# A change to a kernel

A Trainium2 kernel in Tile. Each change is traced through the code before it is run; then its result is given, and at the end why.

## The reference

~~~python
import math
import jax, jax.numpy as jnp
from jax import lax
import numpy as np
D_MODEL = 1024
BATCH = 1
SEQ = 1024
DEPTH = 2
N_A = DEPTH // 2
N_B = DEPTH - N_A
EXPAND = 2
A_WIDTH = EXPAND * D_MODEL
POOL_WINDOWS = (2, 4, 8, 16)
N_POOL_GROUPS = len(POOL_WINDOWS)
GROUP_WIDTH = A_WIDTH // N_POOL_GROUPS
HEAD_DIM = 64
N_HEADS = D_MODEL // HEAD_DIM
N_KV_HEADS = max(1, N_HEADS // 8)
GQA_GROUPS = N_HEADS // N_KV_HEADS
B_WIDTH = N_HEADS * HEAD_DIM
WINDOW = 128
BLOCK = 128
N_BUCKETS = 32
MAX_DISTANCE = 128
EPS = 1e-6
NEG_INF = -1e30
kernel_name = "yoco_pool_swa_sink_hybrid"
def rmsnorm(x, g):
    xf = x.astype(jnp.float32)
    y = xf * lax.rsqrt(jnp.mean(xf * xf, axis=-1, keepdims=True) + EPS)
    return y.astype(x.dtype) * g
def modulate(h, shift, scale):
    return h * (1 + scale[:, None, :]) + shift[:, None, :]
def t5_causal_buckets():
    i = np.arange(BLOCK)[:, None]
    j = np.arange(2 * BLOCK)[None, :]
    n = np.maximum(i + BLOCK - j, 0)
    max_exact = N_BUCKETS // 2
    large = max_exact + (np.log(np.maximum(n, 1) / max_exact) / math.log(MAX_DISTANCE / max_exact)
                         * (N_BUCKETS - max_exact)).astype(np.int32)
    large = np.minimum(large, N_BUCKETS - 1)
    return np.where(n < max_exact, n, large).astype(np.int32)
def band_mask(n_blocks):
    i = jnp.arange(BLOCK)[:, None]
    j = jnp.arange(2 * BLOCK)[None, :]
    rel = i + BLOCK - j
    band = (rel >= 0) & (rel < WINDOW)
    blk = jnp.arange(n_blocks)[:, None, None]
    return band[None] & ((blk > 0) | (j[None] >= BLOCK))
def causal_multiscale_pool(u):
    S = u.shape[1]
    uf = u.astype(jnp.float32)
    csp = jnp.pad(jnp.cumsum(uf, axis=1), ((0, 0), (1, 0), (0, 0)))
    t = jnp.arange(S)
    outs = []
    for g, w in enumerate(POOL_WINDOWS):
        c_g = csp[..., g * GROUP_WIDTH:(g + 1) * GROUP_WIDTH]
        upper = c_g[:, 1:]
        lower = jnp.pad(c_g, ((0, 0), (w, 0), (0, 0)))[:, 1:S + 1]
        count = jnp.minimum(t + 1, w).astype(jnp.float32)[None, :, None]
        outs.append((upper - lower) / count)
    return (jnp.concatenate(outs, axis=-1) - uf).astype(u.dtype)
def pool_mixer(h, w_in, w_group, scale, w_out):
    B, S, _ = h.shape
    u, z = jnp.split(h @ w_in, 2, axis=-1)
    p = causal_multiscale_pool(u).reshape(B, S, N_POOL_GROUPS, GROUP_WIDTH)
    y = jnp.einsum('bsgc,gcd->bsgd', p, w_group).reshape(B, S, A_WIDTH) * scale
    return (y * jax.nn.silu(z)) @ w_out
def shared_kv_blocks(x, c_act, kv_norm_g, kv_ada_w, kv_ada_b, w_kv):
    B, S, _ = x.shape
    nb = S // BLOCK
    shift, scale = jnp.split(c_act @ kv_ada_w + kv_ada_b, 2, axis=-1)
    hk = modulate(rmsnorm(x, kv_norm_g), shift, scale)
    kv = (hk @ w_kv).reshape(B, S, 2, N_KV_HEADS, HEAD_DIM)
    k, v = kv[:, :, 0], kv[:, :, 1]
    def to_band(t):
        prev = jnp.pad(t, ((0, 0), (BLOCK, 0), (0, 0), (0, 0)))[:, :S]
        prev = prev.reshape(B, nb, BLOCK, N_KV_HEADS, HEAD_DIM)
        cur = t.reshape(B, nb, BLOCK, N_KV_HEADS, HEAD_DIM)
        return jnp.concatenate([prev, cur], axis=2).transpose(1, 0, 2, 3, 4)
    return to_band(k), to_band(v)
def swa_sink_mixer(h, kb, vb, pos_bias, mask, w_in, sinks, w_out):
    B, S, _ = h.shape
    nb = S // BLOCK
    q, z = jnp.split(h @ w_in, 2, axis=-1)
    q = q * (HEAD_DIM ** -0.5)
    qb = q.reshape(B, nb, BLOCK, N_KV_HEADS, GQA_GROUPS, HEAD_DIM).transpose(1, 0, 2, 3, 4, 5)
    sink = sinks.astype(jnp.float32).reshape(N_KV_HEADS, GQA_GROUPS)[None, :, :, None, None]
    def block_fn(args):
        qn, kn, vn, mn = args
        s = jnp.einsum('bqhgd,bkhd->bhgqk', qn, kn).astype(jnp.float32) + pos_bias
        s = jnp.where(mn[None, None, None], s, NEG_INF)
        m = jnp.maximum(jnp.max(s, axis=-1, keepdims=True), sink)
        p = jnp.exp(s - m)
        p = p / (jnp.sum(p, axis=-1, keepdims=True) + jnp.exp(sink - m))
        return jnp.einsum('bhgqk,bkhd->bqhgd', p.astype(vn.dtype), vn)
    o = lax.map(block_fn, (qb, kb, vb, mask))
    o = o.transpose(1, 0, 2, 3, 4, 5).reshape(B, S, B_WIDTH)
    return (o * jax.nn.silu(z)) @ w_out
def setup_inputs(seed: int = 0) -> dict:
    key = jax.random.key(seed)
    ks = jax.random.split(key, 18)
    D, E, GW = D_MODEL, A_WIDTH, GROUP_WIDTH
    nrm = jax.random.normal
    f32 = jnp.float32
    return {
        "x": nrm(ks[0], (BATCH, SEQ, D), f32),
        "c": nrm(ks[1], (BATCH, D), f32),
        "norm_g": 1.0 + 0.05 * nrm(ks[2], (DEPTH, D), f32),
        "ada_w": 0.5 * D ** -0.5 * nrm(ks[3], (DEPTH, D, 3 * D), f32),
        "ada_b": 0.02 * nrm(ks[4], (DEPTH, 3 * D), f32),
        "a_w_in": D ** -0.5 * nrm(ks[5], (N_A, D, 2 * E), f32),
        "a_w_group": GW ** -0.5 * nrm(ks[6], (N_A, N_POOL_GROUPS, GW, GW), f32),
        "a_scale": 1.0 + 0.1 * nrm(ks[7], (N_A, E), f32),
        "a_w_out": E ** -0.5 * nrm(ks[8], (N_A, E, D), f32),
        "kv_norm_g": 1.0 + 0.05 * nrm(ks[9], (D,), f32),
        "kv_ada_w": 0.5 * D ** -0.5 * nrm(ks[10], (D, 2 * D), f32),
        "kv_ada_b": 0.02 * nrm(ks[11], (2 * D,), f32),
        "w_kv": D ** -0.5 * nrm(ks[12], (D, 2 * N_KV_HEADS * HEAD_DIM), f32),
        "b_w_in": D ** -0.5 * nrm(ks[13], (N_B, D, 2 * B_WIDTH), f32),
        "b_sinks": 0.5 * nrm(ks[14], (N_B, N_HEADS), f32),
        "b_w_out": B_WIDTH ** -0.5 * nrm(ks[15], (N_B, B_WIDTH, D), f32),
        "rel_bias": 0.5 * nrm(ks[16], (N_BUCKETS, N_HEADS), f32),
        "final_g": 1.0 + 0.05 * nrm(ks[17], (D,), f32),
    }
def reference(x, c, norm_g, ada_w, ada_b, a_w_in, a_w_group, a_scale, a_w_out,
              kv_norm_g, kv_ada_w, kv_ada_b, w_kv, b_w_in, b_sinks, b_w_out,
              rel_bias, final_g):
    S = x.shape[1]
    nb = S // BLOCK
    c_act = jax.nn.silu(c)
    buckets = t5_causal_buckets()
    pos_bias = rel_bias[buckets].astype(jnp.float32).transpose(2, 0, 1)
    pos_bias = pos_bias.reshape(N_KV_HEADS, GQA_GROUPS, BLOCK, 2 * BLOCK)[None]
    mask = band_mask(nb)
    kb = vb = None
    for l in range(DEPTH):
        shift, scale, gate = jnp.split(c_act @ ada_w[l] + ada_b[l], 3, axis=-1)
        if l < N_A:
            h = modulate(rmsnorm(x, norm_g[l]), shift, scale)
            y = pool_mixer(h, a_w_in[l], a_w_group[l], a_scale[l], a_w_out[l])
        else:
            if l == N_A:
                kb, vb = shared_kv_blocks(x, c_act, kv_norm_g, kv_ada_w, kv_ada_b, w_kv)
            j = l - N_A
            h = modulate(rmsnorm(x, norm_g[l]), shift, scale)
            y = swa_sink_mixer(h, kb, vb, pos_bias, mask, b_w_in[j], b_sinks[j], b_w_out[j])
        x = x + gate[:, None, :] * y
    return rmsnorm(x, final_g)
_drawn_inputs = setup_inputs
def setup_inputs(seed=0):
    import zlib
    import numpy as np
    out = dict(_drawn_inputs(seed))
    spreads = {}
    factors = {'norm_g': 3.9,
     'ada_b': 3.756,
     'a_scale': 2.896,
     'kv_norm_g': 8.0,
     'kv_ada_b': 8.0,
     'b_sinks': 64.0,
     'rel_bias': 3.267}
    for name, (base, spread) in spreads.items():
        noise = np.random.default_rng([zlib.crc32(name.encode()), seed]).standard_normal(out[name].shape)
        drawn = base * np.exp(spread * noise) if base else spread * noise
        out[name] = __import__('jax').numpy.asarray(drawn.astype(out[name].dtype))
    for name, factor in factors.items():
        out[name] = (out[name] * factor).astype(out[name].dtype)
    return out
~~~

## The kernel

This version passes the check below. Parts that the changes do not touch are left out, as marked.

~~~python
from contextlib import ExitStack
import sys
import numpy as np
from einops import rearrange as _rearrange
import concourse.bacc as _bacc
import concourse.bass as bass
import concourse.tile as _tile
from concourse import mybir
from concourse.bass_utils import run_bass_kernel_spmd as _run
from concourse.masks import make_identity
from concourse._compat import with_exitstack
F32 = mybir.dt.float32
# ... lines 13 to 16 left out
P = 128
D = 1024
T = 1024
H = 512
KT = D // P
WINDOWS = (2, 4, 8, 16)
EPS = 1e-6
NEG = -1e30
PAD = 16
C_ADAB, C_NG, C_KVB, C_KVG, C_ASC, C_FG, C_SINK = 0, 48, 64, 80, 88, 104, 112
NPACK = 128
LAGS = (6.2, 8.0)
GAPS = (6.9, 6.9, 6.6, 6.6, 6.6, 6.6, 6.6, 6.6)
FIRST = 3.2
PREP = (2.6, 4.0, 2.5)
# ... lines 32 to 41 stand in the diff
def lies(t):
    return t.rearrange("p (b c) -> p b c", b=2)
def apart(t):
    return t.rearrange("p (c b) -> p b c", b=2)
def moving(t):
    return t.rearrange("p (b c) -> p c b", b=2)
def lies_by_block(t):
    return t.rearrange("p (a b c) -> p a b c", b=2, c=P // 2)
def apart_by_block(t):
# ... lines 51 to 62 left out
PE, ACT, DVE, POOL, SP = ENGINES.values()
LAG = {PE: 0.25, ACT: 0.15, DVE: 0.12, POOL: 0.12, SP: 0.0}
class Tile:
    def __init__(self, home, steps, on):
        self.home, self.steps, self.on = home, steps, on
    def cut(self, on, name, *args, **kw):
        return Tile(self.home, (*self.steps, (name, args, kw)), on)
    def __getitem__(self, i):
        first, *rest = i if isinstance(i, tuple) else (i,)
        if self.on.shape[0] == 4 and first != slice(None):
            a, b, _ = first.indices(P)
            first = slice(a // 32, -(-b // 32))
        return self.cut(self.on[(first, *rest)], "__getitem__", i)
    def rearrange(self, how, **kw):
        return self.cut(_rearrange(self.on, how, **kw), "rearrange", how, **kw)
    def bitcast(self, dtype):
        return self.cut(self.on, "bitcast", dtype)
    def unsqueeze(self, i):
        return self.cut(np.expand_dims(self.on, i), "unsqueeze", i)
# ... lines 82 to 85 left out
        for name, args, kw in self.steps:
# ... lines 87 to 95 left out
        self.on = np.arange(rows * int(np.prod(shape[1:]))).reshape(rows, *shape[1:])
        self.ring = pool.rings.setdefault(kw["tag"], []) if "tag" in kw else None
        self.bufs = kw.get("bufs", pool.bufs)
# ... lines 99 to 127 left out
        self.work, self.pool, self.bufs, self.rings = work, pool, bufs, {}
    def tile(self, shape, dtype, **kw):
        home = Home(self, shape, dtype, kw)
        if not self.work.noting:
            home.place()
            home.real()
        return Tile(home, (), home.on)
# ... lines 135 to 144 left out
        self.at, self.engine, self.length, self.kb, self.f = at, engine, length, kb, f
        self.due, self.lag = due, LAG[engine]
        self.needs, self.next, self.held, self.done, self.ready = set(), [], False, None, 0.0
class Work:
# ... lines 149 to 159 left out
    def add(self, engine, name, frame, f, args, kw):
        self.count += 1
        line, file = frame.f_lineno, frame.f_code.co_filename
        outs = [kw["out"] if "out" in kw else args[0], kw.get("accum_out")]
        tiles = [a for a in (*args, *kw.values()) if isinstance(a, Tile)]
# ... lines 165 to 173 left out
        n.tiles = tiles
# ... lines 175 to 184 left out
def cost(engine, name, out, tiles, op):
    n = out.columns() if isinstance(out, Tile) else 0
    more = "scalar_tensor" in name or len(tiles) > 2 and engine == ACT
# ... lines 188 to 203 left out
def in_list(notes, begin):
# ... lines 205 to 230 left out
    def sooner(n, now):
        late = max(0.0, free[PE] - queue[-1].want) if queue else 0.0
# ... lines 233 to 247 left out
    for _ in notes:
# ... lines 249 to 264 left out
        (queue.pop() if n.engine == PE else waiting[n.engine].remove(n))
# ... lines 266 to 272 left out
        for m in n.next:
            left[m] -= 1
            m.ready = max(m.ready, n.done + (n.lag if m.engine != n.engine else 0.0))
            if not left[m] and m.engine != PE:
                waiting[m.engine].append(m)
    return sorted(notes, key=lambda n: (n.begin, n.at))
@with_exitstack
def trunk(ctx, tc, xT, x_again, c, pack, ada_first, ada_rest, wu0_in, wg0_in, wa, wg, wao, wkv,
# ... lines 281 to 283 left out
    def pool(name, bufs, on=ctx, **kw):
        return Pool(nc, on.enter_context(tc.tile_pool(name=name, bufs=bufs, **kw)), bufs)
# ... lines 286 to 288 left out
    hp = pool("hpool", 8)
    sp = pool("small", 2)
# ... lines 291 to 293 left out
    def bank(tag):
        return pp.tile([P, H], F32, tag=tag, name="ps_" + tag, bufs=BANKS[tag])
# ... lines 296 to 300 left out
    def half(q):
        return slice(q * H, (q + 1) * H)
    pk = cp.tile([P, NPACK], F32, name="pk")
    xt, xk = [], []
    def new_x():
        xt[:] = [xp.tile([P, 2, T], F32, tag="x", name="x", bufs=4) for _ in range(KT // 2)]
        xk[:] = [xt[k // 2][:, k % 2, :] for k in range(KT)]
# ... lines 308 to 332 left out
    def split_w(raw):
        wh = wp.tile([P, 1024], F32R, tag="wh", name="wh")
        nc.scalar.copy(out=wh, in_=raw)
        wl = wp.tile([P, 1024], F32R, tag="wl", name="wl")
        nc.vector.tensor_sub(out=wl, in0=raw, in1=wh.bitcast(F32))
        return wh, wl
    def fetch(*srcs):
        r = []
        for src in srcs:
            r.append(wp.tile([P, 1024], F32, tag="raw", name="raw"))
            nc.sync.dma_start(r[-1], src)
        return r
    def load_w(src):
        return split_w(*fetch(src))
    kept_w, turns = {}, [0]
    def keep(key, hi, lo, queue=nc.sync):
        kept_w[key] = [kp.tile([P, 1024], F32, name="kw") for _ in range(2)]
        for dst, src in zip(kept_w[key], (hi, lo)):
            queue.dma_start(dst, src.bitcast(F32))
# ... lines 352 to 355 left out
    def rstd_stats(sq, n, more=None):
# ... lines 357 to 377 left out
            sqh[q] = sp.tile([P, H], F32, tag="xn", name="sqh", bufs=5)
            nc.scalar.activation(sqh[q], xs, AF.Square)
        else:
            sq_t[n, q] = sp.tile([P, H], F32, tag="xn", name="sq", bufs=5)
            nc.scalar.activation(sq_t[n, q], xs, AF.Square)
    def square_a(n, q, add=None):
        if n:
            (add or nc.vector).tensor_add(out=sqh[q], in0=sqh[q], in1=sq_t.pop((n, q)))
    def square_add(n, q, add=None):
        square_s(n, q)
        square_a(n, q, add)
    def dense_mm(ps, w, off, acts, k, n):
        lh, ll = w[0][:, off + k * P:off + (k + 1) * P], w[1][:, off + k * P:off + (k + 1) * P]
        mm(ps, lh, acts(k, 0), start=k == 0, stop=False)
        mm(ps, lh, acts(k, 1), start=False, stop=False)
        mm(ps, ll, acts(k, 0), start=False, stop=k == n - 1)
    def passes(ps, w, off, acts, n, start=True, stop=True):
        ks = list(range(n)) if isinstance(n, int) else n
        for k in ks:
            lh = w[0][:, off + k * P:off + (k + 1) * P]
            ll = w[1][:, off + k * P:off + (k + 1) * P]
            for s, (lhs, hl) in enumerate(((lh, 0), (lh, 1), (ll, 0))):
                for q, p in ps:
                    mm(p, lhs, acts(k, hl, q), start=start and k == ks[0] and s == 0,
                       stop=stop and k == ks[-1] and s == 2)
    with ExitStack() as sa:
        ap = pool("apool", 1, sa)
        def tmp(n=PAD + T):
            return ap.tile([P, 2 * PAD + T], F32, tag="tmp", name="tmp", bufs=3)[:, :n]
        def unit(name, dtype=F32R, shape=(P, 2, 2, H)):
            return ap.tile(list(shape), dtype, tag="h", name=name, bufs=6)
        slots_at = []
        def slot(name):
            if not slots_at:
                slots_at.append(ap.tile([P, SLOT_FILL], F32, name="fill2"))
            return ap.tile([P, 2, H], F32R, tag="wo", name=name, bufs=4)
        dp = pool("dram", 1, sa, space=bass.MemoryType.DRAM)
        first_t = unit("first", F32, (P, 2, T))
        cact = ap.tile([P, T], F32, name="cact")
        raw0 = wp.tile([P, 1024], F32, tag="raw", name="raw")
        def ada_dot(raw, ca, col, bcol):
            nc.vector.tensor_tensor_reduce(
                out=raw, in0=raw, in1=ca, scale=0.5, scalar=pk[:, bcol:bcol + 1],
                op0=ALU.mult, op1=ALU.add, accum_out=adac[:, col:col + 1])
        rest_cols = ([(16 + i, C_ADAB + 16 + i) for i in range(8)]
                     + [(48 + i, C_KVB + i) for i in range(16)]
                     + [(24 + i, C_ADAB + 24 + i) for i in range(24)])
        rest_at = [0]
        def ada_step():
            if rest_at[0] < len(rest_cols):
                i = rest_at[0]
                raw = tmp()[:, :T]
                nc.sync.dma_start(raw, ada_rest[i])
                ada_dot(raw, cact, *rest_cols[i])
                rest_at[0] += 1
# ... lines 433 to 439 left out
        second_t = ap.tile([P, 2, T], F32, tag="szu", name="second", bufs=1)
# ... lines 441 to 444 left out
        raws, ads = {}, {}
        def fetch_c(ci):
            nc.sync.dma_start(wgr[:, ci, :], wg0_in[ci])
            if ci:
                raws[ci] = (wp.tile([P, 1024], F32, tag="raw", name="raw") if ci == 1
# ... lines 450 to 461 left out
        def split_wg(ci):
            raw, hi, lo = wgr[:, ci, :], *[t[:, ci, :] for t in wgs]
            nc.scalar.copy(out=hi, in_=raw)
            nc.vector.tensor_sub(out=lo, in0=raw, in1=hi.bitcast(F32))
        def split_wu(ci, cols=slice(0, T), high=nc.scalar.copy):
            if len(wus) <= ci:
                wus.append(hp.tile([P, 2, T], F32R, tag="h", name="wu"))
# ... lines 469 to 472 left out
        def join_mm(m, ps, ci, passes=(0, 1, 2)):
# ... lines 474 to 493 left out
        def block(k, q):
            c, i = k // 4, k % 4
            if (q, c) == (1, 0):
                if (k, q) not in blk_k:
                    t = slot("a21")
                    blk_k[k, q] = t[:, 0, :], t[:, 1, :]
            elif (k, q) not in blk_k:
                if (q, c, i // 2) not in blk:
                    blk[q, c, i // 2] = hp.tile([P, 2, 2, H], F32R, tag="h", name="ha")
                t = blk[q, c, i // 2]
                blk_k[k, q] = t[:, i % 2, 0, :], t[:, i % 2, 1, :]
            return blk_k[k, q]
# ... lines 506 to 509 left out
        def first_h(k, q):
            a, b, h, _ = first_parts(k, q)
# ... lines 512 to 514 left out
        def first_l(k, q):
            _, b, h, l = first_parts(k, q)
# ... lines 517 to 519 left out
        def first_mm(k, q, passes=(0, 1, 2)):
# ... lines 521 to 523 left out
            order = [(s, i) for s in passes for i in range(4)]
            if (k, q) == (KT - 1, 1):
                order.sort(key=lambda e: e[1])
            for s, i in order:
                w, hl = ((0, 0), (1, 0), (0, 1))[s]
# ... lines 529 to 580 left out
        nc.scalar.activation(ctanh, cact, AF.Tanh, scale=0.5)
# ... lines 582 to 625 left out
        nc.scalar.copy(out=rbs[0], in_=bc)
# ... lines 627 to 639 left out
        nc.scalar.copy(out=rbs[1], in_=bc)
# ... lines 641 to 646 left out
        late = [0]
# ... lines 648 to 667 left out
        def next_bank():
            i = ring[0]
            ring[0] += 1
            return bank(("d", "tp", "d", "o", "d", "S", "d", "S")[i % 8])
# ... lines 672 to 702 left out
        def pool_split(g, ct, u):
            cur = pooled(g, u)
            p = pts[ct] = xp.tile([P, 2, T], F32R, tag="x", name="p", bufs=4)
            hi, lo = p[:, 0, :], p[:, 1, :]
# ... lines 707 to 709 left out
        def sum_part(i, j, hl):
            return sums_t[i][j // 2][:, j % 2, hl, :]
        def block_sums(j):
            if j % 2 == 0:
                for i in range(4):
                    sums_t[i].append(hp.tile([P, 2, 2, H], F32R, tag="h", name="hs") if i == 0
# ... lines 716 to 720 left out
            add, sub = ALU.add, ALU.subtract
            parts = ((0, f22, f21, bs, f22, add, add), (2, f21, f11, None, f21, None, sub),
                     (1, f11, f22, b1, f11, sub, sub), (3, f12, f12, b2, f11, add, sub))
            for i, s, a, shift, b, op0, op1 in parts:
# ... lines 725 to 729 left out
                nc.scalar.copy(out=sum_part(i, j, 0), in_=s)
            for i, s, *_ in parts:
                nc.vector.tensor_sub(out=sum_part(i, j, 1), in0=s,
                                     in1=sum_part(i, j, 0).bitcast(F32))
        def weight_parts(raws):
            ws = [None] * 7
            def new(i):
                t = (wp.tile([P, 2, H], F32R, tag=("wh", "wl")[i in (1, 5)], name="ws")
                     if i in (0, 1, 4, 5) else slot("ws"))
                ws[i] = t
            for i in (0, 1, 2, 6, 3, 4, 5):
                new(i)
            full = lambda: sp.tile([P, H], F32, tag="xn", name="tw", bufs=5)
            b11, b21 = raws[0][:, half(0)], raws[0][:, half(1)]
            b12, b22 = raws[1][:, half(0)], raws[1][:, half(1)]
            def split(i, src):
                nc.scalar.copy(out=ws[i][:, 0, :], in_=src)
                nc.vector.tensor_sub(out=ws[i][:, 1, :], in0=src, in1=ws[i][:, 0, :].bitcast(F32))
# ... lines 748 to 752 left out
            yield ws
# ... lines 754 to 756 left out
            yield ws
# ... lines 758 to 760 left out
            yield ws
            split(4, diff(b22, b12))
            split(5, b22)
            split(6, t4)
            yield ws
        def weight_blocks(raws):
            return list(weight_parts(raws))[-1]
        def product(ps, w, acts, start):
            for k in range(4):
                lh, ll = w[:, 0, k * P:(k + 1) * P], w[:, 1, k * P:(k + 1) * P]
# ... lines 771 to 779 stand in the diff
                return ps
            a, e = next_bank(), next_bank()
            product(a, ws[0], b_acts(0, 0), True)
            b = seed(a)
            product(e, ws[1], s_acts(0), True)
            p5 = sp.tile([P, H], F32, tag="xn", name="p5", bufs=5)
            nc.scalar.copy(out=p5, in_=e)
            product(a, ws[2], s_acts(1), False)
            c = seed(a)
            product(b, ws[3], b_acts(0, 1), False)
            evac(0, 0, b, None)
            product(a, ws[4], s_acts(2), False)
            d = seed(a)
            evac(1, 1, a, p5)
            product(c, ws[5], s_acts(3), False)
            evac(1, 0, c, p5)
            product(d, ws[6], b_acts(1, 1), False)
            evac(0, 1, d, None)
        def take_u(u, q, ps, more):
            dst = u[:, PAD + q * H:PAD + (q + 1) * H]
            if more is None:
                nc.scalar.copy(out=dst, in_=ps)
            else:
                nc.vector.tensor_add(out=dst, in0=ps, in1=more)
        def take_z(sz, q, ps, more):
            if more is not None:
                nc.vector.tensor_add(out=ps, in0=ps, in1=more)
            to, ps = lies(sz[:, half(q)]), apart(ps)
            nc.scalar.activation(to, ps, AF.Tanh, scale=0.5)
            nc.vector.scalar_tensor_tensor(out=to, in0=to, scalar=1.0, in1=ps,
                                           op0=ALU.add, op1=ALU.mult)
        def residual(n, q, ps, col):
            xs = xk[n][:, half(q)]
            if q == 0:
# ... lines 814 to 820 stand in the diff
            gf = tmp()[:, :T] if ys[1] is None else ys[1]
            for q in range(2):
                nc.vector.scalar_tensor_tensor(
# ... lines 824 to 832 stand in the diff
        def take_first(i):
            u = first_u[i] = tmp(2 * PAD + T)
            for q in range(2):
                cs = slice(q * H // 2, (q + 1) * H // 2)
                nc.scalar.copy(out=lies(u)[:, :, cs], in_=apart(psu[i, q]))
            nc.scalar.copy(out=u[:, PAD + H - 1:PAD + H], in_=psu[i, 0][:, 0:1])
        def pool_first(i):
            u, p = first_u.pop(i), tmp()[:, :T]
            to = p.rearrange("p (q b c) -> p q b c", q=2, b=2)
            parts = lambda a: u[:, a:a + H].rearrange("p (q c) -> p q c", q=2)
            even, odd, ahead = [parts(a) for a in (0, PAD + H, PAD + H - 1)]
            nc.vector.tensor_sub(out=to[:, :, 0, :], in0=ahead, in1=even)
            nc.vector.tensor_sub(out=to[:, :, 1, :], in0=even, in1=odd)
            nc.sync.dma_start(kept_y[i], p)
        gate_tiles = [None]
        def gate_first(d):
            y = tmp()[:, :T]
            nc.sync.dma_start(y, kept_y[d])
            gated(d, ([y[:, half(q)] for q in range(2)], y), gate_tiles[0][:, d % 2, :])
        def z_first(d, ps):
            for q in range(2):
                take_z(gate_tiles[0][:, d, :], q, ps[q], None)
# ... lines 855 to 860 stand in the diff
        for g in range(1, 4):
# ... lines 862 to 867 stand in the diff
        pool_first(0)
        take_first(1)
        pool_first(1)
        ps0 = gemm_full(w, 0, z_acts, KT)
        w = load_w(wa[17])
        block_sums(1)
        block_sums(2)
        take_first(2)
        pool_first(2)
        take_first(3)
        ps1 = gemm_full(w, 0, z_acts, KT)
        made = weight_parts(fetch(wa[18], wa[19]))
        next(made)
        block_sums(3)
        next(made)
        gate_tiles[0] = sz_tile()
        z_first(0, ps0)
        pool_first(3)
        next(made)
        z_first(1, ps1)
        w_first = next(made)
# ... lines 889 to 922 stand in the diff
            if kind == "U":
                parts = []
                pair_products(w, lambda *args: parts.append(args))
                for t in (1, 0):
                    u = shifted()
                    for tt, q, ps, more in parts:
# ... lines 929 to 1033 stand in the diff
                self.xn = {}
            def fold_h(self, k, f):
                if k % 2 == 0:
                    self.tiles.append(hp.tile([P, 2, 2, H], F32R, tag="h", name="hm"))
                a, b, h = self.args(k)
                self.xn[k] = f
                nc.vector.scalar_tensor_tensor(out=f, in0=xk[k][:, half(self.q)], scalar=a,
                                               in1=self.rb, op0=ALU.mult, op1=ALU.mult)
                nc.scalar.activation(h, f, AF.Identity, bias=b, scale=1.0)
            def fold_l(self, k):
                _, b, h = self.args(k)
                nc.vector.scalar_tensor_tensor(
                    out=self.tiles[k // 2][:, k % 2, 1, :], in0=self.xn.pop(k),
                    scalar=b, in1=h.bitcast(F32), op0=ALU.add, op1=ALU.subtract)
            def args(self, k):
                a, b = self.a0 + k, self.shift + k
                return acol[:, a:a + 1], adac[:, b:b + 1], self.tiles[k // 2][:, k % 2, 0, :]
            def __call__(self, k, i, q=0):
                return moving(self.tiles[k // 2][:, k % 2, i, :])
        rb = slot("rb")[:, 0, :].bitcast(F32)
        hk0 = Modulated(0, rb, 8, 48)
        h10 = Modulated(0, rb, 16, 24)
        got = {}
        plan = []
        def at(t, f, *args, due=12.0):
            plan.append((t, len(plan), f, args, due))
        def put(k, f, *args):
            got[k] = f(*args)
        def step_h(m, k):
            if k % 2 == 0:
                got["xn"] = tmp()
            m.fold_h(k, got["xn"][:, half(k % 2)])
# ... lines 1066 to 1094 stand in the diff
        def late_load(i):
            got["late", i] = tmp()[:, :T]
            nc.sync.dma_start(got["late", i], ada_rest[rest_at[0] + i])
        def late_dot(i):
            ada_dot(got.pop(("late", i)), cact, *rest_cols[rest_at[0] + i])
        row = kp.tile([KT, P], F32, name="row")
        n_late = len(rest_cols) - rest_at[0]
        for i in range(n_late):
            at(-0.6, late_load, i)
            at(4.2 + 1.35 * i, late_dot, i)
        at(9.0, lambda: nc.scalar.dma_start(row.rearrange("n p -> p n"), adac[:, 40:48]))
        at(NT - 0.01, lambda: put("st", rstd_stats, sqh[0], 4))
        at(2 * NT - 0.01, lambda: nc.scalar.copy(out=rb, in_=rstd_spread(got["st"], 4)))
        for i in range(16):
            m = (hk0, h10)[i // 8]
            t = 2 * NT + STEP[0] + STEP[1] * i
            at(t, step_h, m, i % 8, due=0.65 * (i % 8) - 0.5)
            at(t + STEP[2], m.fold_l, i % 8, due=0.65 * (i % 8) - 0.3)
        for j, w in enumerate(("wk", "wv")):
            for k in range(KT):
                def kv_mm(j, k, w):
                    if k == 0:
                        got["ps" + w] = bank("d")
                    dense_mm(got["ps" + w], got[w], 0, hk0, k, KT)
                at(NT * nl + NT * 2 * j + NT / 4 * k, kv_mm, j, k, w)
        for _, _, f, args, nc.due in sorted(plan, key=lambda e: e[:2]):
            f(*args)
# ... lines 1122 to 1129 left out
    class Buf:
        def __init__(self, make, ring=None, turns=0):
            self.make, self.tile, self.touched, self.parts = make, None, [], {}
            self.old = self.before = None
            if ring is not None:
# ... lines 1135 to 1164 left out
        for buf, _ in (*reads, *writes):
            touched.setdefault(buf, buf.touched)
            buf.touched.append(n)
        for buf, part in reads:
# ... lines 1169 to 1171 left out
        for buf, part in writes:
# ... lines 1173 to 1177 left out
    def in_order():
# ... lines 1179 to 1205 left out
        for _ in notes:
            best = None
            for e, some in waiting.items():
                if e == PE:
                    some = queue[-1:] if queue and not left[queue[-1]] else []
                if some:
                    begin = max(free[e], min(n.ready for n in some))
                    n = min((n for n in some if n.ready <= begin),
                            key=lambda n: (n.want, number[n]))
# ... lines 1215 to 1218 left out
            (queue.pop() if n.engine == PE else waiting[n.engine].remove(n))
            free[n.engine] = begin + n.length
            for m in n.next:
# ... lines 1222 to 1227 left out
                if not left[m] and m.engine != PE:
                    waiting[m.engine].append(m)
        return sorted(notes, key=lambda n: (n.begin, number[n]))
# ... lines 1231 to 1236 left out
    X = [there(x) for x in xk]
# ... lines 1238 to 1244 left out
    def dense_step(ps, w, off, acts, k, n, cols):
        ks = slice(off + k * P, off + (k + 1) * P)
# ... lines 1247 to 1255 left out
        ps = bank_of("d")
# ... lines 1257 to 1260 left out
    def keys(q, hk, ps=None):
# ... lines 1262 to 1282 left out
    def values(q, hk, ps=None):
# ... lines 1284 to 1345 left out
    def two_rows(b, kv):
        t = twos[b, kv] = tile_of("vd", bp, [P, 2, 2, 64], F32R, 4)
        def part(x, to):
            of, blk = slice(64 * x, 64 * x + 64), b - x
            note(SP, 0.35, lambda: nc.sync.dma_start(
                t()[to:to + 64, x].bitcast(F32), VS[of, 2 * blk + kv].bitcast(F32)),
                [(VSb, (blk // 4, 0)), (VSb, (blk // 4, 1))], [(t, (x, to))], 2.2)
# ... lines 1353 to 1355 left out
    def attend(q, r, b):
# ... lines 1357 to 1362 left out
        pt = tile_of("P", bp, [P, 4, P + 8], F32, 2)
# ... lines 1364 to 1367 left out
        ks = slice((b - 1) * P if b else 0, (b + 1) * P)
        k_on = [(t, (h, x)) for t in (KHb[kv], KLb[kv]) for h in range(2)
                for x in sorted({max(b - 1, 0) // 4, b // 4})]
        def scores(j):
            bk = bank_of("S")
            s = lambda: bk().rearrange("p (e c) -> p e c", e=2)
            lo = 0 if b else P
# ... lines 1375 to 1412 left out
        def turn():
            to = tp().rearrange("p (h i c) -> p i h c", h=2, i=4)
# ... lines 1415 to 1479 left out
        of = tile_of("of", bp, [P, 2 * P], F32, 1)
# ... lines 1481 to 1514 left out
        sq = tile_of("xn", sp, [P, H], F32, 5) if n else tile_of("rb1", bp, [P, H], F32, 1)
# ... lines 1516 to 1525 left out
            def tile(i, n):
                def done(ps):
                    note(DVE, 0.72, lambda: residual(n, q, ps(), 40), [(ps, 0)], x_on(n, q))
                    if part == 1:
                        note_square(n, q)
                return gemm_steps(w, i * 512, acts, 4, done)
# ... lines 1532 to 1544 left out
            def tile(i, n):
                xs = xk[n][:, H:T - LAST]
                on = [(X[n], 1)]
                def done(ps):
                    note(DVE, 0.6, lambda: nc.vector.scalar_tensor_tensor(
                        out=xs, in0=ps()[:, :H - LAST], scalar=adac[:, 40 + n:41 + n], in1=xs,
                        op0=ALU.mult, op1=ALU.add), [(ps, 0)], on)
                    if n == 0:
                        sqq[0] = tile_of("raw", wp, [P, 1024], F32R, 2)
                    t = sqq[0]
                    sq = lambda x: t().bitcast(F32)[:, x * H:x * H + H - LAST]
                    x = 1 if n else 0
                    note(ACT, 0.5, lambda: nc.scalar.activation(sq(x), xs, AF.Square),
                         on, [(t, x)])
                    if n:
                        note(DVE, 0.6, lambda: nc.vector.tensor_add(
                            out=sq(0), in0=sq(0), in1=sq(1)), [(t, 1)], [(t, 0)])
                    note(ACT, 0.5, lambda: nc.scalar.activation(
                        xs, xs, AF.Copy, scale=pk[:, C_FG + n:C_FG + n + 1]), (), on)
                return gemm_steps(last_w[n2], i * 512, acts, 4, done, H - LAST)
# ... lines 1565 to 1613 left out
        ps = end[n2]
# ... lines 1615 to 1667 left out
        if key in kept_w:
# ... lines 1669 to 1677 left out
        raw = tile_of("raw1", bp, [P, 1024], F32, 2)
        src = (wb if key[0] == "b" else wbo)[key[1:]]
# ... lines 1680 to 1705 left out
    def note_stats(sq, n, more=None):
# ... lines 1707 to 1738 left out
                bank_row, bc = bc, tile_of("xn", sp, [P, H], F32, 5)
                note(ACT, 0.55, lambda: nc.scalar.copy(
                    out=bc()[:, :n * P], in_=bank_row()[:, :n * P]), [(bank_row, 0)], [(bc, 0)])
            def tile(k, on=()):
                xs = xk[k][:, ts]
                if n == 4:
                    note(DVE, 0.8, lambda: nc.vector.scalar_tensor_tensor(
                        out=xs, in0=xs, scalar=pk[:, C_FG + k:C_FG + k + 1], in1=bc(),
                        op0=ALU.mult, op1=ALU.mult), [(bc, 0)], x_of(k), 5.0)
                elif k == KT - 1:
                    rb = tile_of("xn", sp, [P, H], F32, 5)
                    note(ACT, 0.55, lambda: nc.scalar.copy(
                        out=rb()[:, :n * P], in_=bc()[:, :n * P]), [(bc, 0), *on], [(rb, 0)])
                    note(POOL, 0.9, lambda: nc.gpsimd.tensor_mul(
                        out=xs, in0=xs, in1=rb()[:, :n * P]), [(rb, 0)], x_of(k))
                else:
                    note(DVE, 0.5, lambda: nc.vector.tensor_mul(
                        out=xs, in0=xs, in1=bc()[:, :n * P]), [(bc, 0), *on], x_of(k))
# ... lines 1757 to 1811 left out
        events.sort(key=lambda e: e[:2])
    def advance():
        t, _, gen = events.pop(0)
# ... lines 1815 to 1870 left out
    asked = [fetch_any(specs[i][0]) for i in srcs[1:2]]
# ... lines 1872 to 1877 left out
    for i, (src, run) in enumerate(specs):
# ... lines 1879 to 1908 left out
        cols(f(final_g)), np.repeat(f(b_sinks).reshape(1, 16), P, axis=0)], axis=1))
# ... lines 1910 to 1920 left out
        ada_rest=ct(np.concatenate([at0[2], kvt, at1], axis=0)),
# ... lines 1922 to 1925 left out
        wao=ct(w_o.reshape(2, 8, P, 8, P).transpose(3, 0, 2, 1, 4)).reshape(8, 2, P, 1024),
        wkv=ct(ntile(f(w_kv))).reshape(2, P, 1024),
        wb=ct(ntile(f(b_w_in)[0])).reshape(16, P, 1024),
# ... lines 1929 to 1948 left out
~~~

## The check

Each version is built for the chip and then run in the instruction-level simulator with its race detector on. The run must end, and the outputs must be finite and agree with the reference within bounds. A version can fail by a data race, a semaphore race, a deadlock, NaN or inf, wrong values, a read of memory that it has not written, or a refusal by the build. The simulator fills memory that was never written with NaN and refuses most reads of bytes that still belong to an earlier tile. Tile gives a tile its slot at its first write; tiles of one tag take their slots in the order in which the code first writes them, while other ready work may be reordered; a deadlock over slots is found when the kernel is built.

## Change 1, to the kernel above

~~~diff
--- before.py
+++ after.py
@@ -32,10 +32,9 @@
 FINISH = (1.0, 0.0)
 AFTER = (0.1, 0.8, 1.4)
 STEP = (1.0, 1.75, 2.1)
-LATE = 5
-ADA = (0, 0, 3, 6, 7, 6)
-BESIDE = 6
-JOBS = ("S", "SA", "SA", "SA", "SA", "", "SA", "", "SA", "")
+LATE = 2
+ADA = (1, 2, 2, 2)
+JOBS = ('SAS', 'SAS', 'SA', 'SA', 'SA', 'A', '', '')
 LAST = P
 CONST_FILL = 44
 SLOT_FILL = 32
@@ -771,9 +770,10 @@
                 for s, (lhs, hl) in enumerate(((lh, 0), (lh, 1), (ll, 0))):
                     mm(ps, lhs, acts(k, hl), start=start and k == 0 and s == 0,
                        stop=k == 3 and s == 2, skip_group_check=True)
-        def pair_products(ws, evac):
-            b_acts = lambda q, c: lambda k, hl: moving(block(4 * c + k, q)[hl])
-            s_acts = lambda i: lambda k, hl: moving(sum_part(i, k, hl))
+        def pair_products(ws, evac, b_part=None, s_part=None):
+            b_part, s_part = b_part or (lambda k, q, hl: block(k, q)[hl]), s_part or sum_part
+            b_acts = lambda q, c: lambda k, hl: moving(b_part(4 * c + k, q, hl))
+            s_acts = lambda i: lambda k, hl: moving(s_part(i, k, hl))
             def seed(src):
                 ps = next_bank()
                 nc.scalar.copy(out=ps, in_=src)
@@ -814,7 +814,7 @@
                 xs, ps = lies(xs), apart(ps)
             nc.vector.scalar_tensor_tensor(out=xs, in0=ps, scalar=adac[:, col + n:col + n + 1],
                                            in1=xs, op0=ALU.mult, op1=ALU.add)
-        kept_g = [dp.tile([P, T], F32, name=f"kept_g{i}") for i in range(14)]
+        kept_g = [dp.tile([P, T], F32, name=f"kept_g{i}") for i in range(16)]
         kept_y = [dp.tile([P, T], F32, name=f"kept_y{i}") for i in range(4)]
         z_acts = lambda k, hl, q: moving(block(k, q)[hl])
         def gated(i, ys, sz):
@@ -824,9 +824,7 @@
                     out=lies(gf[:, half(q)]), in0=(apart if ys[1] is None else lies)(ys[0][q]),
                     scalar=asch[:, i:i + 1], in1=lies(sz[:, half(q)]),
                     op0=ALU.mult, op1=ALU.mult)
-            if i < 14:
-                nc.sync.dma_start(kept_g[i], gf)
-            return gf
+            nc.sync.dma_start(kept_g[i], gf)
         def sz_tile():
             return ap.tile([P, 2, T], F32, tag="szu", name="sz", bufs=1)
         first_u = {}
@@ -855,6 +853,10 @@
         def pair_w(kind, g, j):
             if kind == "Y":
                 return load_w(wg[g, j])
+            if kind == "H":
+                return load_w(wao[j, 1])
+            if kind == "O":
+                return weight_blocks(fetch(wao[j, 0], wao[4 + j, 0]))
             t = (16 if kind == "Z" else 0) + 4 * g + 2 * j
             return weight_blocks(fetch(wa[t], wa[t + 1]))
         steps = [("Z", 0, 1), ("U", 1, 0), ("U", 1, 1)]
@@ -862,6 +864,7 @@
             if g > 1:
                 steps += [("U", g, 0), ("U", g, 1)]
             steps += [("Z", g, 0), ("Y", g, 0), ("Z", g, 1), ("Y", g, 1)]
+        steps += [("O", 0, m) for m in range(4)] + [("H", 0, n) for n in range(KT)]
         w = split_w(*first_raw)
         block_sums(0)
         take_first(0)
@@ -889,34 +892,93 @@
         gate_first(0)
         gate_first(1)
         g_parts, g_units = {}, {}
-        def split_g(k, raws):
-            if k % 2 == 0:
-                g_units[0] = hp.tile([P, 2, 2, H], F32R, tag="h", name="gh")
-                if k < 12:
-                    g_units[1] = unit("gh")
-                elif k == 12:
-                    g_units[1] = ap.tile([P, 2, 2, H], F32R, tag="szu", name="gh", bufs=1)
-            for q in range(2):
-                t = slot("gh") if q == 1 and k >= 14 else g_units[q][:, k % 2]
-                g_parts[k, q] = t[:, 0, :], t[:, 1, :]
-                raw, hi, lo = raws[q], t[:, 0, :], t[:, 1, :]
-                nc.scalar.copy(out=hi, in_=raw)
-                nc.vector.tensor_sub(out=lo, in0=raw, in1=hi.bitcast(F32))
-        def gather(*ks):
-            for k in ks:
-                if k % 2 or k in (4, 6):
-                    raws = [sp.tile([P, H], F32, tag="xn", name="gr", bufs=5) for _ in range(2)]
-                    for q in range(2):
-                        nc.sync.dma_start(raws[q], kept_g[k][:, half(q)])
-                else:
-                    raw = tmp()[:, :T]
-                    nc.sync.dma_start(raw, kept_g[k])
-                    raws = [raw[:, half(q)] for q in range(2)]
-                split_g(k, raws)
+        def bring(k, q, tiles, j):
+            t = g_parts[k, q] = tiles[:, j % 2]
+            nc.sync.dma_start(t[:, 1, :].bitcast(F32), kept_g[k][:, half(q)])
+        def part(t):
+            lo = t[:, 1, :]
+            nc.scalar.copy(out=t[:, 0, :], in_=lo.bitcast(F32))
+            nc.vector.tensor_sub(out=lo, in0=lo.bitcast(F32), in1=t[:, 0, :].bitcast(F32))
+        g_sums = {}
+        kept_s = [[dp.tile([P, T], F32, name=f"kept_s{j}{i}") for i in range(2)]
+                  for j in range(4)]
+        def sum_up(j):
+            raws = [tmp()[:, :T] for _ in range(2)]
+            for raw, k in zip(raws, (j, 4 + j)):
+                nc.sync.dma_start(raw, kept_g[k])
+            s1, s2, s3, s0 = [raw[:, half(q)] for raw in raws for q in range(2)]
+            for out, a, b, op in ((s0, s0, s2, ALU.add), (s2, s1, s2, ALU.subtract),
+                                  (s1, s0, s1, ALU.subtract), (s3, s3, s1, ALU.subtract)):
+                nc.vector.tensor_tensor(out=out, in0=a, in1=b, op=op)
+            for to, raw in zip(kept_s[j], raws):
+                nc.sync.dma_start(to, raw)
+        def first_half():
+            for of, q, hall, on in ((0, 0, hp, g_parts), ((1, 1), 0, hp, g_sums),
+                                    ((0, 0), 1, None, g_sums), (4, 0, hp, g_parts),
+                                    ((0, 1), 2, None, g_sums), ((1, 0), 3, None, g_sums),
+                                    (4, 1, hp, g_parts)):
+                for j in range(4):
+                    if j % 2 == 0:
+                        tiles = (unit("gs") if hall is None else
+                                 hp.tile([P, 2, 2, H], F32R, tag="h", name="gb"))
+                    t = tiles[:, j % 2]
+                    if on is g_parts:
+                        on[of + j, q] = t
+                        src = kept_g[of + j][:, half(q)]
+                    else:
+                        on[q, j] = t
+                        src = kept_s[j][of[0]][:, half(of[1])]
+                    nc.sync.dma_start(t[:, 1, :].bitcast(F32), src)
+                    part(t)
+        def second_half():
+            for k in range(8, 16):
+                if k % 2 == 0:
+                    g_units.update({0: hp.tile([P, 2, 2, H], F32R, tag="h", name="gh"),
+                                    1: unit("gh")})
+                for q in range(2):
+                    bring(k, q, g_units[q], k)
+                    part(g_parts[k, q])
         def again_x(*ks):
             for k in ks:
                 for q in range(2):
                     nc.sync.dma_start(xk[k][:, half(q)], x_again[k * P:(k + 1) * P, half(q)])
+        ws, outs = {}, {}
+        staged = [1, 8, 9, 2, 3, 10, 11]
+        def ask():
+            if not jobs:
+                return
+            raw = tmp()[:, :1024]
+            kind = jobs.pop(0)
+            if kind == "A":
+                i = rest_at[0]
+                nc.sync.dma_start(raw, ada_rest[i])
+                rest_at[0] += 1
+                asked.append(lambda: ada_dot(raw, cact, *rest_cols[i]))
+            else:
+                i = staged.pop(0)
+                nc.sync.dma_start(raw, wb[i])
+                asked.append(lambda: stage_split(i, raw))
+        def stage_split(i, raw):
+            hi = stage_hi[i % 2].rearrange("p a c -> p (a c)")
+            nc.scalar.copy(out=hi, in_=raw)
+            lo = raw.bitcast(F32R)
+            nc.vector.tensor_sub(out=lo, in0=raw, in1=hi.bitcast(F32))
+            keep(("b", i), hi, lo)
+        def g_acts(k, hl, q):
+            return moving(g_parts[8 + k, q][:, hl, :])
+        def out_first(n, q, ps, more):
+            if more is not None:
+                nc.vector.tensor_add(out=ps, in0=ps, in1=more)
+            residual(n, q, ps, 16)
+        def out_second(n):
+            qs = (0, 1) if n < LATE else (0,)
+            got = [next_bank() for _ in qs]
+            passes([(q, got[q]) for q in qs], ws[n], 0, g_acts, KT)
+            for q in qs:
+                residual(n, q, got[q], 16)
+            for q in qs:
+                square_add(n, q)
+        jobs, asked = list("".join(JOBS)), []
         nxt = w_first
         for i, (kind, g, j) in enumerate(steps):
             w, nxt = nxt, pair_w(*steps[i + 1]) if i + 1 < len(steps) else None
@@ -929,105 +991,57 @@
                         if tt == t:
                             take_u(u, q, ps, more)
                     pool_split(g, 2 * j + t, u)
+                for _ in range(((0, 0), (0, 0), (3, 3), (0, 0))[g][j]):
+                    ada_step()
             elif kind == "Z":
                 gate_tiles[0] = sz = sz_tile()
                 pair_products(w, lambda t, q, ps, more: take_z(sz[:, t, :], q, ps, more))
                 for d in ((2, 3) if g == 0 else ()):
                     gate_first(d)
-                for _ in range(5 * j if 0 < g < 3 else 0):
+                for _ in range(((0, 0), (4, 5), (2, 4), (0, 0))[g][j]):
                     ada_step()
+                for i in (((), ()), ((), ()), ((0,), (1,)), ((2, 3), ()))[g][j]:
+                    sum_up(i)
                 if (g, j) == (3, 1):
-                    gather(0, 1, 2, 3)
+                    first_half()
+            elif kind == "O":
+                if j == 0:
+                    new_x()
+                again_x(j, 4 + j)
+                pair_products(w, lambda t, *args, j=j: out_first(j + 4 * t, *args),
+                              lambda k, q, hl: g_parts[k, q][:, hl, :],
+                              lambda i, k, hl: g_sums[i, k][:, hl, :])
+                for _ in range(ADA[j]):
+                    ada_step()
+                if j == 3:
+                    second_half()
+            elif kind == "H":
+                if j == 0:
+                    stage_hi = [slot("stage") for _ in range(2)]
+                    for _ in range(2):
+                        ask()
+                ws[j] = w
+                out_second(j)
+                for _ in JOBS[j]:
+                    asked.pop(0)()
+                    ask()
             else:
                 for t in range(2):
                     ps = gemm_full(w, t * 512, lambda k, hl, q: moving(pts[k][:, hl, :])[:, q * H // 2:(q + 1) * H // 2],
                                    [0, 1, 3, 2])
-                    gf = gated(4 * g + 2 * j + t, (ps, None), gate_tiles[0][:, t, :])
-                    if (g, j) == (3, 1):
-                        split_g(14 + t, [gf[:, half(q)] for q in range(2)])
-                for _ in range(2 if g < 3 else 0):
+                    gated(4 * g + 2 * j + t, (ps, None), gate_tiles[0][:, t, :])
+                for _ in range(((0, 0), (2, 2), (2, 2), (3, 0))[g][j]):
                     ada_step()
-        def half_w(n, hf):
-            return load_w(wao[n, hf])
-        def g_acts(hf):
-            return lambda k, hl, q: moving(g_parts[8 * hf + k, q][hl])
-        order = ([(0, 0), (1, 0), (0, 1), (1, 1)]
-                 + [(n, hf) for n in range(2, KT) for hf in range(2)])
-        ws, outs = {}, {}
-        staged = [1, 8, 9, 2, 3, 10, 11]
-        def ask():
-            if not jobs:
-                return
-            raw = tmp()[:, :1024]
-            kind = jobs.pop(0)
-            if kind == "A":
-                i = rest_at[0]
-                nc.gpsimd.dma_start(raw, ada_rest[i])
-                rest_at[0] += 1
-                asked.append(lambda: ada_dot(raw, cact, *rest_cols[i]))
-            else:
-                i = staged.pop(0)
-                nc.gpsimd.dma_start(raw, wb[i])
-                asked.append(lambda: stage_split(i, raw))
-        def stage_split(i, raw):
-            hi = stage_hi[i % 2].rearrange("p a c -> p (a c)")
-            nc.scalar.copy(out=hi, in_=raw)
-            lo = raw.bitcast(F32R)
-            nc.vector.tensor_sub(out=lo, in0=raw, in1=hi.bitcast(F32))
-            keep(("b", i), hi, lo, nc.gpsimd)
-        ws[0, 0] = half_w(0, 0)
-        gather(4, 5, 6, 7)
-        def out_half(i):
-            n, hf = order[i]
-            qs = (0, 1) if n < LATE else (0,)
-            if hf == 0:
-                outs[n] = [next_bank() for _ in qs]
-            passes([(q, outs[n][q]) for q in qs], ws[n, hf], 0, g_acts(hf), KT,
-                   hf == 0, hf == 1)
-            if hf == 1:
-                for q in qs:
-                    residual(n, q, outs[n][q], 16)
-                for q in qs:
-                    square_add(n, q)
-        raw = fetch(wao[order[1]])
-        for i in range(BESIDE):
-            ws[order[i + 1]] = split_w(*raw)
-            raw = fetch(wao[order[i + 2]])
-            if i == 0:
-                gather(8, 9)
-                new_x()
-                again_x(0)
-                gather(10, 11, 12, 13)
-            else:
-                again_x(i)
-            for _ in range(ADA[i]):
-                ada_step()
-            out_half(i)
-        stage_hi = [slot("stage") for _ in range(2)]
-        jobs, asked = list("".join(JOBS)), []
-        for _ in range(3):
-            ask()
-        for i in range(BESIDE, len(order)):
-            if i + 1 < len(order):
-                ws[order[i + 1]] = split_w(*raw)
-            if i + 2 < len(order):
-                raw = fetch(wao[order[i + 2]])
-            if i < KT:
-                again_x(i)
-            for _ in JOBS[i - BESIDE]:
-                asked.pop(0)()
-                ask()
-            out_half(i)
         assert not staged
         mod_scale(8, 56, C_KVG)
         mod_scale(16, 32, C_NG + 8)
         late = list(range(LATE, KT))[::-1]
         def last_chunk(i):
-            n, c = late[i // 4], i % 4
+            n, c = late[i // 2], i % 2
             if c == 0:
-                got[n] = bank(("S", "d")[i // 4 % 2])
-            passes([(1, got[n])], ws[n, c // 2], (c % 2) * 512,
-                   lambda k, hl, q: moving(g_parts[4 * c + k, q][hl]), 4, c == 0, c == 3)
+                got[n] = bank(("S", "d")[i // 2 % 2])
+            passes([(1, got[n])], ws[n], c * 512,
+                   lambda k, hl, q: g_acts(4 * c + k, hl, q), 4, c == 0, c == 1)
         class Modulated:
             def __init__(self, q, rb, a0, shift):
                 self.q, self.rb, self.a0, self.shift, self.tiles = q, rb, a0, shift, []
@@ -1066,29 +1080,29 @@
         def get_raw(key, src):
             lraw[key] = fetch(src)[0]
         def take_h(key):
-            w = (ws if isinstance(key, tuple) else got)[key] = [
+            w = (ws if isinstance(key, int) else got)[key] = [
                 wp.tile([P, 1024], F32R, tag=t, name=t) for t in ("wh", "wl")]
             nc.scalar.copy(out=w[0], in_=lraw[key])
         def take_l(key):
-            w = (ws if isinstance(key, tuple) else got)[key]
+            w = (ws if isinstance(key, int) else got)[key]
             nc.vector.tensor_sub(out=w[1], in0=lraw.pop(key), in1=w[0].bitcast(F32))
             if key in again:
                 keep(again[key], *w)
         lraw = {}
         again = {"wk": ("kv", 0), "wv": ("kv", 1), "wq": ("b", 0)}
         NT = 12 * 0.2157
-        nl = 4 * len(late)
-        weights = ([((n, hf), wao[n, hf]) for n in late[1:] for hf in range(2)]
+        nl = 2 * len(late)
+        weights = ([(n, wao[n, 1]) for n in late[1:]]
                    + [("wk", wkv[0]), ("wv", wkv[1]), ("wq", wb[0])])
         for i, (key, src) in enumerate(weights):
-            t = NT * 2 * (i + 1)
+            t = NT * 2 * i
             at(t - 4 * NT + 1.31 if i > 1 else -1.0, get_raw, key, src)
             at(t + 0.05, take_h, key, due=-0.2)
             at(t + 1.3, take_l, key, due=0.2)
         for i in range(nl):
             at(NT * i, last_chunk, i)
-            if i % 4 == 3:
-                t, n = NT * (i + 1), late[i // 4]
+            if i % 2 == 1:
+                t, n = NT * (i + 1), late[i // 2]
                 at(t + AFTER[0], lambda n: residual(n, 1, got[n], 16), n, due=3.0)
                 at(t + AFTER[1], square_s, n, 1, due=3.0)
                 at(t + AFTER[2], square_a, n, 1, due=3.0)
~~~

### Trace

1. Hunks in order.
- Constants: LATE 5→2, ADA and JOBS new, BESIDE gone.
- `pair_products` takes optional activation sources.
- `kept_g` grows 14→16 DRAM tiles, and `gated` always stores.
- `pair_w` gains kinds "H" and "O", and `steps` gains 4 O and 8 H entries.
- `gather`/`split_g` give way to `bring`, `part`, `sum_up`, `first_half` and `second_half`. These use hp "h", ap "h", tmp and 8 DRAM tiles `kept_s`.
- The staging code moves up, from the gpsimd queue to sync.
- The loop gets O and H branches and new `ada_step` counts.
- The tail walks 2 chunks per late column, with `ws` keyed by int.

2. Is the algebra of `sum_up` that of `block_sums`? There, f22=f21+f22, f21=f11-f21, f11=f22-f11, f12=f12-f11. Here s1,s2 are halves 0,1 of row block j, and s3,s0 are halves 0,1 of 4+j. So s1=f11, s2=f21 (q=1,c=0, the pair named "a21"), s3=f12, s0=f22. The four operations are s0+s2, s1-s2, s0-s1, s3-s1, in that order, with the same operands. It matches.

3. Does `first_half` pick the right halves? `kept_s[j][0]` holds s1|s2 and `[1]` holds s3|s0. Sum 0 reads (1,1)=s0, sum 1 (0,0)=s1, sum 2 (0,1)=s2, sum 3 (1,0)=s3. The products ask b_acts(0,0), (0,1) and (1,1), that is `g_parts` 0-3 q0, 4-7 q0 and 4-7 q1. All three are loaded; (1,0) is never asked.

4. Are the DRAM rows written before they are read? Z(0,1) and the two calls before the loop store 0..3; Y(1,0) and Y(1,1) store 4..7. `sum_up(0)` runs at Z(2,0), (1) at Z(2,1), (2) and (3) at Z(3,0). `first_half` runs at Z(3,1). `second_half` reads 8..15 at O3, after Y(3,1) stored 14 and 15. These are pool tiles, so the loads are ordered behind the stores.

5. Slots. `first_half` takes hp tiles: 2 (g0-3 q0), 2 (sum 0), 2 (g4-7 q0), 2 (g4-7 q1), which is 8 of 8. It takes 2+2+2 units, 6 of 6. The old holders are blocks and sums, last read by the products of Z(3,1), which is already emitted, so every wait points backwards. `second_half` takes 4 hp and 4 units after O3's products. `Modulated` later takes 8 hp tiles: 4 are free, and 4 hold q0 parts last read in H7; late chunks read only q=1, in the units. No cycle.

6. Weight sets. An O set takes three "wo" slots, two "wh" and two "wl", as the U sets do. The call that makes the next set stands before the current products in the code, a shape already present in U(1,0)→U(1,1). O3→H0 is pair set to `load_w`, as Z→Y is. Stage takes two "wo" slots at H0, after O3's readers. `rb` takes one more of four.

7. Are rows and outputs matched? `wao` is indexed n, hf, p, k, c. `wao[j,0]` half 0 is k 0-3 and half 1 is k 4-7, as b11/b21 expect. evac t=0 is n=j and t=1 is n=j+4, as `out_first(j + 4 * t, ...)` has it. The lambda receives t plus (q, ps, more), matching the four positional arguments.

8. In-place add: `out_first` adds p5 into bank a after `d = seed(a)` has copied it. Both PSUM and SBUF inputs are legal on the vector engine: only one comes from PSUM, and the write is fp32. `residual` then adds to x. The first half is added for all n and both q. The second half comes from `out_second` for q=0 and n<2, and from late chunks for n=7..2 with q=1. Every pair is covered once.

9. x tiles: `new_x` at O0 reuses the four "x" slots whose `pts` were last read in Y(3,1). `again_x(j, 4+j)` for j=0..3 loads all eight rows before their own residual. Squares wait until `out_second` or, for q=1 of n=2..7, until the tail, after both additions.

10. ada counts: U(3) 3+3, Z 4+5+2+4, Y 2+2+2+2+3, giving 32. ADA adds 7, so 39. JOBS has A: 1+1+1+1+1+1=6, so 45; `n_late`=3. Residual columns 16-23 are indices 0-7, done in g=1. `mod_scale` needs indices up to 39, which are done. Late columns 45-47 are dotted at 4.2, 5.55 and 6.9, before the row copy at 9.0. Could the printed lines miss an earlier `ada_step`? The left-out ranges do not show it; up to three more steps would only lower `n_late`.

11. JOBS has S: 2+2+1+1+1=7, equal to `staged`. There are 13 pops; 2 initial asks plus one per pop give 13 real asks and two empty returns, so `asked` never runs dry. tmp holds 2 tiles of 3 there. The late loads hold 3; the first `step_h` tmp at 6.18 follows the dot at 4.2, and the second at 9.68 follows the one at 5.55.

12. Tail: `weights[i]` is taken at 2·NT·i+0.05 and used from 2·NT·(i+1). With two "wh" slots, i=1 needs `ws[7]`, whose chunks are at 0 and NT. Raw i=2 is fetched at 1.31, after `take_l` of i=0 at 1.3; i=3 at 2NT+1.31, after 2NT+1.3. wk is i=5, taken at 10NT and used at 12NT since nl=12; wv is used at 14NT. The sixth late bank is "d", emptied at 12NT+0.1, before the second key/value bank at 14NT.

13. `part`: the DMA writes raw fp32 into the low half, hi is rounded from it, and then the low half is overwritten as F32R before any matmul. Could the move from gpsimd to sync reorder data? Each `keep` reads tiles whose writers Tile tracks, and each load waits for its slot, so queue order carries nothing.

14. Forecast: no fault is found. The riskiest access is `first_half` overwriting the block and sum tiles; it closes because it is emitted after `pair_products` of Z(3,1), with exactly 8 and 6 slots. What remains is a rounding bound for the extra seven-product scheme, and left-out lines that might use a removed name.

Verdict before the run: it passes the check (chance of passing: 85 in 100).

### Result

The version passed the check. It also gave the right result on a Trainium2 chip.

## Why change 1 passed

A near version gave wrong values:

~~~text
output 0 (1, 1024, 1024): relative error 8.110e-01 (under 2e-2 is asked for); farthest at (0, 608, 984): 5.9843430519104 for -5.551168918609619
~~~

From that version to this one:

~~~diff
--- before.py
+++ after.py
@@ -35,5 +35,5 @@
 LATE = 2
 ADA = (1, 2, 2, 2)
-JOBS = ("SAASA", "SAASA", "SAA", "SA", "SA", "AA", "A", "A")
+JOBS = ('SAS', 'SAS', 'SA', 'SA', 'SA', 'A', '', '')
 LAST = P
 CONST_FILL = 44
@@ -908,5 +908,5 @@
                 nc.sync.dma_start(raw, kept_g[k])
             s1, s2, s3, s0 = [raw[:, half(q)] for raw in raws for q in range(2)]
-            for out, a, b, op in ((s0, s0, s2, ALU.add), (s2, s2, s1, ALU.subtract),
+            for out, a, b, op in ((s0, s0, s2, ALU.add), (s2, s1, s2, ALU.subtract),
                                   (s1, s0, s1, ALU.subtract), (s3, s3, s1, ALU.subtract)):
                 nc.vector.tensor_tensor(out=out, in0=a, in1=b, op=op)
@@ -992,4 +992,6 @@
                             take_u(u, q, ps, more)
                     pool_split(g, 2 * j + t, u)
+                for _ in range(((0, 0), (0, 0), (3, 3), (0, 0))[g][j]):
+                    ada_step()
             elif kind == "Z":
                 gate_tiles[0] = sz = sz_tile()
@@ -997,5 +999,5 @@
                 for d in ((2, 3) if g == 0 else ()):
                     gate_first(d)
-                for _ in range(((0, 0), (2, 5), (2, 5), (0, 0))[g][j]):
+                for _ in range(((0, 0), (4, 5), (2, 4), (0, 0))[g][j]):
                     ada_step()
                 for i in (((), ()), ((), ()), ((0,), (1,)), ((2, 3), ()))[g][j]:
@@ -1029,5 +1031,5 @@
                                    [0, 1, 3, 2])
                     gated(4 * g + 2 * j + t, (ps, None), gate_tiles[0][:, t, :])
-                for _ in range(2 if g < 3 else 3 * (1 - j)):
+                for _ in range(((0, 0), (2, 2), (2, 2), (3, 0))[g][j]):
                     ada_step()
         assert not staged
~~~

The easiest place to break it is `sum_up`. The output projection's first half now uses seven products, so its activation sums must carry the signs that `pair_products` expects. `block_sums` fixes them: its entry for sum 2 is `(2, f21, f11, None, f21, None, sub)`, that is f11 - f21. With s1 as f11 and s2 as f21, the tuple `(s2, s1, s2, ALU.subtract)` gives the same.

The near version had `(s2, s2, s1, ALU.subtract)`, the negative. The other three tuples do not read the new s2, so only sum 2 flipped. Its product, `product(a, ws[4], s_acts(2), False)`, goes into bank a, which is then copied to d. These leave as `evac(1, 1, a, p5)` and `evac(0, 1, d, None)`, so every q=1 output is wrong. That fits a finite error of 8.110e-01 with its farthest point at token 608, past H = 512.

The other differing lines move ada work. Counted out, the near version does 25+7+14 = 46 ada columns before the tail and this one 32+7+6 = 45. Both leave the rest to `late_dot`, so they likely have no part in the error. The deciding rule, equal sum definitions for equal products, comes from the code.

The trace in hindsight. The forecast was right. Step 2 decided it: it compared all four operations, operand order included, with `block_sums`, which is exactly where the near version failed. Step 3 closed the selection of halves.

Step 10 has a false label: "U(3) 3+3". The table `((0, 0), (0, 0), (3, 3), (0, 0))` puts those six steps at g = 2, and no other U step has any. The sums 32, 39, 45 and the three late columns recount correctly.

Step 6 closed the "wo" slots by precedent: two sets need six slots of four. Step 12 rested on the number of "d" banks, in left-out lines. The pass settles both, as well as the rounding doubt of step 14.

To carry over. When a seven-product scheme is reused on data staged elsewhere, match every precomputed sum with the original, operand order of each subtraction and in-place update order included, and then check which sum index reads it.
